# A change to a kernel

A Trainium2 kernel in Tile. Each change is traced through the code before it is run; then its result is given, and at the end why.

## The inputs

From the reference program:

~~~python
D_MODEL = 1024
BATCH = 1
SEQ = 256
DEPTH = 1
MEM_LEN = 256
HEAD_DIM = 64
LRU_WIDTH = D_MODEL // 2
LRU_BLOCKS = 8
LRU_BLOCK_W = LRU_WIDTH // LRU_BLOCKS
CONV_W = 4
LRU_C = 8.0
MOBA_HEADS = 4
MOBA_WIDTH = MOBA_HEADS * HEAD_DIM
MOBA_BLOCK = 256
MOBA_TOPK = 3
Q_CHUNK = 128
MEM_HEADS = 4
MEM_WIDTH = MEM_HEADS * HEAD_DIM
MIX_WIDTH = LRU_WIDTH + MOBA_WIDTH + MEM_WIDTH
IN_WIDTH = 2 * LRU_WIDTH + 3 * MOBA_WIDTH + MEM_WIDTH
D_FF = ((8 * D_MODEL // 3 + 127) // 128) * 128
NORM_EPS = 1e-6
kernel_name = "hymba_rglru_moba_memxattn_macaron"
_drawn_inputs = setup_inputs
def setup_inputs(seed: int = 0) -> dict:
    key = jax.random.key(seed)
    ks = jax.random.split(key, 24)
    def normal(k, shape, scale):
        return jax.random.normal(k, shape, jnp.float32) * scale
    def gain(k, n):
        return 1.0 + 0.02 * jax.random.normal(k, (DEPTH, n), jnp.float32)
    u = jax.random.uniform(ks[12], (DEPTH, LRU_WIDTH), jnp.float32, minval=0.9, maxval=0.999)
    a0 = u ** (1.0 / LRU_C)
    lam = jnp.log(a0) - jnp.log1p(-a0)
    return {
        "x": normal(ks[0], (BATCH, SEQ, D_MODEL), 1.0),
        "mem": normal(ks[1], (BATCH, MEM_LEN, D_MODEL), 1.0),
        "ffn1_norm": gain(ks[2], D_MODEL),
        "ffn1_w_in": normal(ks[3], (DEPTH, D_MODEL, 2 * D_FF), D_MODEL ** -0.5),
        "ffn1_w_out": normal(ks[4], (DEPTH, D_FF, D_MODEL), D_FF ** -0.5),
        "mix_norm": gain(ks[5], D_MODEL),
        "mem_norm": gain(ks[6], D_MODEL),
        "w_in": normal(ks[7], (DEPTH, D_MODEL, IN_WIDTH), D_MODEL ** -0.5),
        "lru_conv_w": normal(ks[8], (DEPTH, CONV_W, LRU_WIDTH), CONV_W ** -0.5),
        "lru_conv_b": normal(ks[9], (DEPTH, LRU_WIDTH), 0.01),
        "lru_a_w": normal(ks[10], (DEPTH, LRU_BLOCKS, LRU_BLOCK_W, LRU_BLOCK_W), LRU_BLOCK_W ** -0.5),
        "lru_a_b": normal(ks[11], (DEPTH, LRU_BLOCKS, LRU_BLOCK_W), 0.01),
        "lru_x_w": normal(ks[13], (DEPTH, LRU_BLOCKS, LRU_BLOCK_W, LRU_BLOCK_W), LRU_BLOCK_W ** -0.5),
        "lru_x_b": normal(ks[14], (DEPTH, LRU_BLOCKS, LRU_BLOCK_W), 0.01),
        "lru_lambda": lam,
        "moba_q_norm": gain(ks[15], HEAD_DIM),
        "moba_k_norm": gain(ks[16], HEAD_DIM),
        "mem_w_kv": normal(ks[17], (DEPTH, D_MODEL, 2 * MEM_WIDTH), D_MODEL ** -0.5),
        "mem_q_norm": gain(ks[18], HEAD_DIM),
        "mem_k_norm": gain(ks[19], HEAD_DIM),
        "w_out": normal(ks[20], (DEPTH, MIX_WIDTH, D_MODEL), MIX_WIDTH ** -0.5),
        "ffn2_norm": gain(ks[21], D_MODEL),
        "ffn2_w_in": normal(ks[22], (DEPTH, D_MODEL, 2 * D_FF), D_MODEL ** -0.5),
        "ffn2_w_out": normal(ks[23], (DEPTH, D_FF, D_MODEL), D_FF ** -0.5),
    }
def setup_inputs(seed=0):
    import zlib
    import numpy as np
    out = dict(_drawn_inputs(seed))
    spreads = {}
    factors = {'ffn1_norm': 6.277,
     'mix_norm': 6.405,
     'mem_norm': 8.0,
     'lru_conv_b': 9.424,
     'lru_a_b': 64.0,
     'lru_x_b': 55.219,
     'moba_q_norm': 8.0,
     'moba_k_norm': 8.0,
     'mem_q_norm': 8.0,
     'mem_k_norm': 8.0,
     'ffn2_norm': 21.656}
    for name, (base, spread) in spreads.items():
        noise = np.random.default_rng([zlib.crc32(name.encode()), seed]).standard_normal(out[name].shape)
        drawn = base * np.exp(spread * noise) if base else spread * noise
        out[name] = __import__('jax').numpy.asarray(drawn.astype(out[name].dtype))
    for name, factor in factors.items():
        out[name] = (out[name] * factor).astype(out[name].dtype)
    return out
~~~

## The kernel

This version passes the check below. Parts that the changes do not touch are left out, as marked.

~~~python
from contextlib import ExitStack, contextmanager
import concourse.bass as bass
import concourse.tile as tile
from concourse import mybir
from concourse._compat import with_exitstack
from concourse.masks import make_identity
F32 = mybir.dt.float32
F32R = mybir.dt.float32r
I32 = mybir.dt.int32
AF = mybir.ActivationFunctionType
OP = mybir.AluOpType
AX = mybir.AxisListType
P = 128
D = 1024
SEQ = 256
NT = SEQ // P
KT = D // P
DFF = 2816
FC = 256
NFC = DFF // FC
HD = 64
NH = 4
LRU = 512
CT = LRU // P
EPS = 1e-6
NEG = -1e30
RAW_BUFS = 3
HOOKS = (0, 6, 9)
# ... lines 29 to 38 stand in the diff
@with_exitstack
def hymba_layer(ctx, tc, x, mem, ffn1_norm, ffn1_w_in, ffn1_w_out, mix_norm, mem_norm, w_in,
                lru_conv_w, lru_conv_b, lru_a_w, lru_a_b, lru_x_w, lru_x_b, lru_lambda,
                moba_q_norm, moba_k_norm, mem_w_kv, mem_q_norm, mem_k_norm, w_out,
                ffn2_norm, ffn2_w_in, ffn2_w_out, out):
    nc = tc.nc
    pool = lambda name, bufs=1, **kw: ctx.enter_context(tc.tile_pool(name=name, bufs=bufs, **kw))
    cst = pool("cst")
    sm = pool("sm", 4)
# ... lines 48 to 50 left out
    hlp = pool("hl", HL_BUFS)
# ... lines 52 to 54 left out
    big = pool("big", 6)
    ps_h = pool("ps_h", 2, space=bass.MemoryType.PSUM)
    ps_t = pool("ps_t", 2, space=bass.MemoryType.PSUM)
    ps_o = pool("ps_o", 4, space=bass.MemoryType.PSUM)
    mm = nc.tensor.matmul
# ... lines 60 to 63 left out
    def in_order():
        traced = nc.cur_bb.bb.instructions
        at = len(traced)
        yield
        last = {}
        for i in traced[at:]:
            if i.engine in last:
                tc.add_manual_dep(i, last[i.engine], mybir.DependencyInfo(
                    mybir.DependencyClass.NoSync, mybir.DependencyReason.DATA), reason="in_order")
# ... lines 73 to 87 stand in the diff
        def load(self, part=None):
            if self.raw is None:
                self.raw = rawp.tile([P, 2048], F32, name="raw")
                self.todo = self.loads(self.raw)
            n = len(self.todo) if part is None else part
            for dst, src in self.todo[:n]:
                nc.sync.dma_start(dst, src)
            self.todo = self.todo[n:]
        def halve(self, i, ways=1, pool_ways=()):
            raw = self.raw[:, i * 1024:(i + 1) * 1024]
            hi = hlp.tile([P, 1024], F32R, name="whi")
            lo = hlp.tile([P, 1024], F32R, name="wlo")
            for w in range(ways):
                s = slice(w * 1024 // ways, (w + 1) * 1024 // ways)
                nc.scalar.activation(hi[:, s], raw[:, s], AF.Copy)
                sub = nc.gpsimd.tensor_sub if w in pool_ways else nc.vector.tensor_sub
                sub(lo[:, s], raw[:, s], hi[:, s].bitcast(F32))
                k = self.tiles // 2
                yield hi.rearrange("p (k n) -> p k n", k=k), lo.rearrange("p (k n) -> p k n", k=k)
    def finish(steps):
        for u in steps:
            pass
        return u
    def in_unit(w, c0s, width, k0, single=False):
        wv = w[0].rearrange("(k p) n -> p k n", p=P)
        def loads(raw):
            v = raw.rearrange("p (k s w) -> p k s w", k=4, w=width)
            if single:
                wide = wv.rearrange("p k (s n) -> p k s n", s=len(c0s))[:, :, :, c0s[0]:c0s[0] + width]
                return [(v[:, k], wide[:, k0 + k]) for k in range(4)]
            return [(v[:, :, s], wv[:, k0:k0 + 4, c0:c0 + width]) for s, c0 in enumerate(c0s)]
        return Unit(4, loads)
# ... lines 120 to 122 left out
    def split(dh, dl, src):
        nc.scalar.activation(dh, src, AF.Copy)
        nc.vector.tensor_sub(dl, src, dh.bitcast(F32))
    def rsqrt(ss, n, count, out):
        v = sm.tile([P, n], F32, name="var", tag="var")
        nc.gpsimd.tensor_scalar(v, ss, 1.0 / count, EPS, op0=OP.mult, op1=OP.add)
        nc.gpsimd.tensor_tensor(out, v, mhalf[:, :n], op=OP.pow)
    def row_scale(a, name):
        scr = cm.tile([P, D], mybir.dt.bfloat16, name="scr", tag="scr", bufs=1)
        ss = sm.tile([P, 1], F32, name="ss", tag="ss")
        nc.scalar.activation(scr, a, AF.Square, accum_out=ss)
# ... lines 134 to 138 left out
    def transposed_steps(a, g, t, pre, src_pool=None):
        pl = src_pool or xtp
        h = pl.tile([P, KT, P], F32R, name=f"{pre}h{t}", tag=f"xh{t}" if src_pool is None else "big")
        l = pl.tile([P, KT, P], F32R, name=f"{pre}l{t}", tag=f"xl{t}" if src_pool is None else "big")
        ps, ss = [], []
        for b in range(2):
            p = ps_t.tile([P, 4, P], F32, name="tp", tag="tp")
            ps.append(p)
            for k in range(4):
                nc.tensor.transpose(p[:, k, :], a[:, (4 * b + k) * P:(4 * b + k + 1) * P], ident)
            yield h, l
        for b in range(2):
            s = cm.tile([P, 4, P], F32, name="xg", tag="xg")
            ss.append(s)
            nc.vector.tensor_mul(s, ps[b], g[:, 4 * b:4 * b + 4, None].to_broadcast([P, 4, P]))
            yield h, l
        for b in range(2):
            nc.scalar.activation(h[:, 4 * b:4 * b + 4, :], ss[b], AF.Copy)
            yield h, l
        for b in range(2):
            ks = slice(4 * b, 4 * b + 4)
            nc.vector.tensor_sub(l[:, ks, :], ss[b], h[:, ks, :].bitcast(F32))
            yield h, l
    stream = []
    def project(units, xT, use, wide=False):
        hs = {}
        high, low = ((0, 0),), ((0, 1), (1, 0))
        def part(q):
            def go(u, ts=range(NT), parts=high + low):
                for t in ts:
                    if t not in hs:
                        hs[t] = (ps_o if wide else ps_h).tile([P, 512], F32, name="h", tag="o" if wide else "h")
                    x = xT()[t]
                    for k in range(2):
# ... lines 173 to 180 stand in the diff
    def ffn(xT, rs, w1, w2, first, done, hooks={}):
        st = {}
        def begin():
            st["cx"] = ExitStack()
            st["ff"] = st["cx"].enter_context(tc.tile_pool(name="ff", bufs=2))
            st["rh"], st["rr"] = [], []
            for t in range(NT):
                a = sm.tile([P, 1], F32, name="rh", tag="keep", bufs=16)
                nc.vector.tensor_scalar(a, rs[t], 0.5, None, op0=OP.mult)
                b = sm.tile([P, 1], F32, name="rr", tag="keep", bufs=16)
                nc.vector.tensor_mul(b, a, rs[t])
                st["rh"].append(a)
                st["rr"].append(b)
            st["o"] = [[None, None], [None, None]]
        def use(c):
            def go(t, h):
                if c == 0 and t == 0:
                    begin()
                ff = st["ff"]
                th = ff.tile([P, FC], F32, name="th", tag="th")
                nc.scalar.activation(th, h[:, :FC], AF.Tanh, scale=st["rh"][t])
                s1 = ff.tile([P, FC], F32, name="s1", tag="s1")
                nc.vector.scalar_tensor_tensor(s1, th, 1.0, h[:, :FC], op0=OP.add, op1=OP.mult)
                g = ff.tile([P, FC], F32, name="g", tag="g", bufs=3)
                nc.vector.scalar_tensor_tensor(g, h[:, FC:], st["rr"][t], s1, op0=OP.mult, op1=OP.mult)
                st["g", c, t] = g
                if c == 0 and t == 1:
                    turn(0)
            return go
        def turn(c):
            ff = st["ff"]
            p = ps_t.tile([P, 2, NT, P], F32, name="tp", tag="tp")
            for t in range(NT):
                for k in range(2):
                    nc.tensor.transpose(p[:, k, t, :], st["g", c, t][:, k * P:(k + 1) * P], ident)
            gh = ff.tile([P, 2, NT, P], F32R, name="gh", tag="gh")
            gl = ff.tile([P, 2, NT, P], F32R, name="gl", tag="gl")
            split(gh, gl, p)
            st["gT", c] = gh, gl
        def rows(c, k, t, hfs, u):
            gh, gl = st["gT", c]
            for hf in hfs:
                if c == k == 0:
                    st["o"][t][hf] = ps_o.tile([P, 512], F32, name="o", tag="o")
# ... lines 225 to 256 left out
    ident = cst.tile([P, P], F32, name="ident")
# ... lines 258 to 268 left out
        p = ps_t.tile([P, n], F32, name="tp", tag="tp")
# ... lines 270 to 273 left out
    cols = {}
# ... lines 275 to 280 left out
    def parameters():
        srcs = (("g2", mix_norm.rearrange("o (k p) -> (o k) p", p=P), KT),
# ... lines 283 to 286 left out
                ("cw", lru_conv_w.rearrange("o j (k p) -> (o j k) p", p=P), 4 * CT),
                ("ba", lru_a_b.rearrange("o (c s) d -> (o c) (s d)", s=2), CT),
                ("bx", lru_x_b.rearrange("o (c s) d -> (o c) (s d)", s=2), CT),
                ("nq", moba_q_norm, 1), ("nk", moba_k_norm, 1), ("nmq", mem_q_norm, 1), ("nmk", mem_k_norm, 1))
        n = sum(s[2] for s in srcs)
        rows = cst.tile([n, P], F32, name="prm")
        at = 0
        for name, src, k in srcs:
            if k > 1:
                nc.sync.dma_start(rows[at:at + k, :], src)
            else:
                for i in range(2):
                    nc.sync.dma_start(rows[at:at + 1, i * HD:(i + 1) * HD], src)
            cols[name] = slice(at, at + k)
            at += k
        pt = rows_T(rows, n, "prmT")
        for name in cols:
            cols[name] = pt[:, cols[name]]
        for name, w in (("wa", lru_a_w), ("wx", lru_x_w)):
            wt = cst.tile([P, CT, P], F32, name=name)
            nc.gpsimd.memset(wt, 0.0)
            for i in range(2):
                nc.sync.dma_start(wt[i * HD:(i + 1) * HD, :, i * HD:(i + 1) * HD],
                                    w[0].rearrange("(c s) i o -> s i c o", s=2)[i])
            cols[name] = wt
        for name in ("ba", "bx"):
# ... lines 313 to 318 stand in the diff
            cols[name] = h
        lam = cols["lam"]
        t0 = cst.tile([P, CT], F32, name="sp0")
        nc.scalar.activation(t0, lam, AF.Abs)
        e0 = cst.tile([P, CT], F32, name="sp1")
        nc.scalar.activation(e0, t0, AF.Exp, scale=-1.0)
        d0 = cst.tile([P, CT], F32, name="sp2")
        nc.vector.tensor_scalar(d0, e0, 2.0, None, op0=OP.add)
        nc.vector.reciprocal(d0, d0)
        y0 = cst.tile([P, CT], F32, name="sp3")
        nc.vector.tensor_mul(y0, e0, d0)
        y2 = cst.tile([P, CT], F32, name="sp4")
        nc.vector.tensor_mul(y2, y0, y0)
        acc = cst.tile([P, CT], F32, name="sp5")
        nc.vector.tensor_scalar(acc, y2, 1.0 / 17, None, op0=OP.mult)
        for m in (15, 13, 11, 9, 7, 5, 3):
            nc.vector.scalar_tensor_tensor(acc, acc, 1.0 / m, y2, op0=OP.add, op1=OP.mult)
        nc.vector.scalar_tensor_tensor(acc, acc, 1.0, y0, op0=OP.add, op1=OP.mult)
        nl = cst.tile([P, CT], F32, name="sp6")
        nc.vector.tensor_scalar(nl, lam, -1.0, 0.0, op0=OP.mult, op1=OP.max)
        sp2 = cst.tile([P, CT], F32, name="sp7")
        nc.vector.scalar_tensor_tensor(sp2, acc, 2.0, nl, op0=OP.mult, op1=OP.add)
        spm4 = cst.tile([P, CT], F32, name="sp8")
        nc.vector.tensor_scalar(spm4, sp2, -4.0, None, op0=OP.mult)
        nc.vector.tensor_scalar(sp2, sp2, 2.0, None, op0=OP.mult)
        cols["sp2"], cols["spm4"] = sp2, spm4
        dist = cm.tile([P, P], F32, name="dist", tag="xg")
        nc.gpsimd.iota(dist, pattern=[[-1, P]], base=0, channel_multiplier=1, allow_small_or_imprecise_dtypes=True)
        b_diag = cst.tile([P, NH, P], F32, name="b_diag")
        b_low = cst.tile([P, NH, P], F32, name="b_low")
        for i, h in enumerate(ORDER):
            slope = 2.0 ** (-8.0 * (h + 1) / NH)
            nc.gpsimd.tensor_scalar(b_low[:, i, :], dist, -slope, -slope * P, op0=OP.mult, op1=OP.add)
            nc.gpsimd.tensor_scalar(b_diag[:, i, :], dist, -slope, None, op0=OP.mult)
            nc.gpsimd.affine_select(out=b_diag[:, i, :], in_=b_diag[:, i, :], compare_op=OP.is_ge, fill=NEG,
                                    base=0, pattern=[[-1, P]], channel_multiplier=1)
        cols["b_diag"], cols["b_low"] = b_diag, b_low
    x1, xT1, r2 = [None, None], [None, None], [None, None]
    def after1(t, o):
        x1[t] = resp.tile([P, D], F32, name=f"xb{t}", tag="res")
        for hf in range(2):
            cs = slice(hf * 512, (hf + 1) * 512)
            nc.vector.scalar_tensor_tensor(x1[t][:, cs], o[hf], 0.5, xs[t][:, cs], op0=OP.mult, op1=OP.add)
        xT1[t] = transposed(x1[t], cols["g2"], t, "b")
        r2[t] = row_scale(x1[t], f"r2_{t}")
    mT, rm = [None, None], [None, None]
    def memory(t):
        a = resp.tile([P, D], F32, name=f"mem{t}", tag="res")
        nc.sync.dma_start(a, mem2d[t * P:(t + 1) * P, :])
        mT[t] = transposed(a, cols["gm"], t, "m", big)
        rm[t] = row_scale(a, f"rm_{t}")
    ffn(lambda: xT, r1, ffn1_w_in, ffn1_w_out, True, after1,
        {HOOKS[0]: lambda: later(parameters), HOOKS[1]: lambda: later(memory, 0), HOOKS[2]: lambda: later(memory, 1)})
    mix = ExitStack()
# ... lines 373 to 463 stand in the diff
        for c in range(CT):
# ... lines 465 to 607 stand in the diff
            for hf in hfs:
# ... lines 609 to 640 stand in the diff
        for hf in range(2):
            y = big.tile([P, 512], F32, name="fin", tag="big")
            cs = slice(hf * 512, (hf + 1) * 512)
            nc.vector.scalar_tensor_tensor(y, o[hf], 0.5, x2[t][:, cs], op0=OP.mult, op1=OP.add)
            nc.sync.dma_start(out2d[t * P:(t + 1) * P, cs], y)
    ffn(lambda: xT2, r3, ffn2_w_in, ffn2_w_out, False, after2)
    order = []
    for u, _, _ in stream:
        if u not in order:
            order.append(u)
    loaded = [0]
    def load_ahead(i):
        done = order.index(stream[i][0]) if i < len(stream) else len(order)
        while loaded[0] < min(len(order), done + RAW_BUFS):
            order[loaded[0]].load()
            loaded[0] += 1
    def start():
# ... lines 658 to 664 left out
        load_ahead(0)
        step = lambda g, n: [next(g) for _ in range(n)][-1]
        halves = [stream[i][0].halve(stream[i][1], 2, POOL[i]) for i in range(4)]
        go = [stream[i][2] for i in range(4)]
        early = cst.tile([P, 1], F32, name="early")
        nc.vector.memset(early, 0.0)
        nc.scalar.activation(early, early, AF.Tanh)
        g1 = rows_T(gr, KT, "g1")
        x0 = transposed_steps(xs[0], g1, 0, "a")
        x1_ = transposed_steps(xs[1], g1, 1, "a")
        us = [step(halves[0], 2)]
        xT[0] = step(x0, 5)
        go[0](us[0], (0,), ((0, 0),))
        step(x0, 3)
        step(x1_, 2)
        go[0](us[0], (0,), ((0, 1), (1, 0)))
        us.append(step(halves[1], 2))
        xT[1] = step(x1_, 2)
        go[1](us[1], (0,))
        step(x1_, 4)
        go[0](us[0], (1,))
        go[1](us[1], (1,))
        for i in (2, 3):
            us.append(step(halves[i], 2))
        go[2](us[2])
        for t in range(NT):
            r1[t] = row_scale(xs[t], f"r1_{t}")
        go[3](us[3])
# ... lines 693 to 707 stand in the diff
        "moba_q_norm", "moba_k_norm", "mem_w_kv", "mem_q_norm", "mem_k_norm", "w_out",
        "ffn2_norm", "ffn2_w_in", "ffn2_w_out"]
_OUT = ((1, SEQ, D), "float32")
def kernel(**inputs):
    import numpy as np
    import concourse.bacc as bacc
    from concourse.bass_utils import run_bass_kernel_spmd
    nc = bacc.Bacc("TRN2", target_bir_lowering=False, num_devices=1)
    arrays, args = {}, []
    for name in _INS:
        a = np.ascontiguousarray(inputs[name])
        arrays[f"in_{name}"] = a
        args.append(nc.dram_tensor(f"in_{name}", a.shape, mybir.dt.from_np(a.dtype), kind="ExternalInput").ap())
    o = nc.dram_tensor("out_0", _OUT[0], mybir.dt.from_np(np.dtype(_OUT[1])), kind="ExternalOutput").ap()
    with tile.TileContext(nc) as tc:
        hymba_layer(tc, *args, o)
    r = run_bass_kernel_spmd(nc, [arrays], core_ids=[0])
    return r.results[0]["out_0"]
~~~

## The check

Each version is built for the chip and then run in the instruction-level simulator with its race detector on. The run must end, and the outputs must be finite and agree with the reference within bounds. A version can fail by a data race, a semaphore race, a deadlock, NaN or inf, wrong values, a read of memory that it has not written, or a refusal by the build. The simulator fills memory that was never written with NaN and refuses most reads of bytes that still belong to an earlier tile. Tile gives a tile its slot at its first write; tiles of one tag take their slots in the order in which the code first writes them, while other ready work may be reordered; a deadlock over slots is found when the kernel is built.

## Change 1, to the kernel above

~~~diff
--- before.py
+++ after.py
@@ -29,10 +29,20 @@
 HL_BUFS = 7
 AHEAD = 3
 POOL = ((0, 1), (), (), ())
-PLAN = dict(mk0=7, mkT0=7, mk1=6, mkT1=5, lxT0=8, lxT1=9, conv0=8, conv1=8, conv2=9, conv3=9, gate_a=10, gate_x=10,
-            lru0=13, lru1=14, lru2=15, lru3=15, lru4=18, lru5=19, qkT0=11, qkT1=11, moba_s0=11, moba_s1=11, moba_y=17,
-            cT0=15, cT1=15, mem_s0=15, mem_s1=15, mem_y=17, out0=21, out1=21)
-WIDE = (0, 0, 0, 0, 0)
+PLAN = dict(
+    mk0=4.2, mk0_r=4.5, mk0_n=5.3, mk0_t=6, mk0_c=6.25, mk1=4.2, mk1_r=4.6, mk1_n=5.6, mk1_t=6.75, mk1_c=7, lx0=8.5,
+    lx0_c=8.75, lx1=9, lx1_c=9.25, conv0=9.5, conv1=10, gate_a=12, gate_a_r=12.2, gate_x=12.5, gate_x_r=12.8,
+    lead=17, rate=13.5, rate_d=14, decay=14.75, newton0=15.5, newton1=15.75, newton2=16, newton3=16.5, root=16.5,
+    drive=17.25, drive2=17.75, scan0=18.5, scan1=19, qk0=12, qk0_r=12.25, qk0_n=13.25, qk0_t=13.75, qk0_c=14,
+    qk1=12.4, qk1_r=12.75, qk1_n=13.75, qk1_t=14.25, qk1_c=14.5, sb0=14.75, sb0_m=15, sb0_e=15.5, sb1=15,
+    sb1_m=15.5, sb1_e=16, vc0=16, vc0_r=16.25, vc0_n=17, vc0_t=17.5, vc0_c=17.75, vc1=16.5, vc1_r=16.75, vc1_n=17.5,
+    vc1_t=18, vc1_c=18.25, sc0=18.5, sc0_m=18.75, sc0_e=19.2, sc1=19, sc1_m=19.25, sc1_e=19.75, yb_p0=16.75,
+    yb_p1=17, yb_p2=17.5, yb_p3=18, yb_c0=17, yb_c1=17.25, yb_c2=17.75, yb_c3=18.25, yb_y0=17.5, yb_y1=17.75,
+    yb_y2=18.25, yb_y3=18.75, yb_n=19, yb_t=19.5, yb_s=19.6, yc_p0=21, yc_p1=21.75, yc_p2=22, yc_p3=22.25,
+    yc_c0=21.2, yc_c1=21.9, yc_c2=22.2, yc_c3=22.5, yc_y0=21.8, yc_y1=22.2, yc_y2=22.5, yc_y3=22.8, yc_n=22.9,
+    yc_t=23.4, yc_s=23.6, g0=19.9, g0_t=20, g0_m=20.3, out0=20.5, out0_m=20.7, g1=20.4, g1_t=20.6, g1_m=20.9,
+    out1=21.25, out1_m=21.4)
+SPLIT = [n - 6 for n in range(28)]
 ORDER = (0, 2, 1, 3)
 GELU_C = 0.7978845608028654
 GELU_K = 0.044715
@@ -73,15 +83,16 @@
             last[i.engine] = i.name
     now, marks, tasks = [0], {}, []
     def at(name, fn, *args):
-        step = marks["kv"] + PLAN[name]
-        if step <= now[0]:
-            fn(*args)
-        else:
-            tasks.append((step, fn, args))
+        tasks.append((marks["kv"] + PLAN[name], fn, args))
     def run_tasks():
-        for task in sorted((t for t in tasks if t[0] <= now[0]), key=lambda t: t[0]):
+        while due := [t for t in tasks if t[0] <= now[0]]:
+            task = min(due, key=lambda t: t[0])
             tasks.remove(task)
             task[1](*task[2])
+    def between(steps):
+        if marks.get("mixer"):
+            now[0] += steps
+            run_tasks()
     class Unit:
         def __init__(self, tiles, loads):
             self.tiles, self.loads, self.raw = tiles, loads, None
@@ -173,8 +184,9 @@
                         for i, j in parts:
                             mm(hs[t], lhsT=x[i][:, 2 * q + k, :], rhs=u[j][:, k, :],
                                start=q == k == i == j == 0, stop=q == 3 and k == 1 and i == 1)
-                    if q == 3:
-                        use(t, hs[t])
+                        if q == 3 and k == 1:
+                            use(t, hs[t])
+                        between(0.25)
             return go
         for q in range(4):
             stream.append((units[q // 2], q % 2, part(q)))
@@ -313,6 +325,9 @@
             h = cst.tile([P, CT], F32, name=name + "h")
             nc.vector.tensor_scalar(h, cols[name], 0.5, None, op0=OP.mult)
             cols[name + "h"] = h
+        h = cst.tile([P, CT], F32, name="ban")
+        nc.vector.tensor_scalar(h, cols["ba"], -1.0, None, op0=OP.mult)
+        cols["ban"] = h
         for name, q, k in (("gb", "nq", "nk"), ("gc", "nmq", "nmk")):
             h = cst.tile([P, 1], F32, name=name)
             nc.vector.scalar_tensor_tensor(h, cols[q], 0.125, cols[k], op0=OP.mult, op1=OP.mult)
@@ -373,91 +388,111 @@
     L = {}
     def heads_T(name, src, n, dsts):
         wk = L["wk"]
-        s3 = src.rearrange("p (h d) -> p h d", d=HD)
         sq = wk.tile([P, n, HD], F32, name="hsq", tag=f"hsq{n}")
-        nc.scalar.activation(sq, s3, AF.Square)
+        nc.scalar.activation(sq, src, AF.Square)
         ss = sm.tile([P, n], F32, name="hss", tag="hss")
-        nc.vector.tensor_reduce(ss, sq, axis=AX.X, op=OP.add)
         r = sm.tile([P, n], F32, name="hr", tag="hr")
-        rsqrt(ss, n, HD, r)
-        nc.vector.tensor_mul(sq, s3, r[:, :, None].to_broadcast([P, n, HD]))
-        at(name, turn_heads, sq.rearrange("p h d -> p (h d)"), n, dsts)
-    def turn_heads(qf, n, dsts):
-        p = ps_t.tile([P, n // 2, P], F32, name="tp", tag="tp")
-        for j in range(n // 2):
-            nc.tensor.transpose(p[:, j, :], qf[:, j * P:(j + 1) * P], ident)
-        for i, (dst, gain) in enumerate(dsts):
-            if gain is None:
-                nc.scalar.activation(dst, p[:, 2 * i:2 * i + 2, :], AF.Copy)
-            else:
-                nc.scalar.activation(dst, p[:, 2 * i:2 * i + 2, :], AF.Copy, scale=gain[:, 0:1])
+        def reduce():
+            nc.vector.tensor_reduce(ss, sq, axis=AX.X, op=OP.add)
+            rsqrt(ss, n, HD, r)
+            at(name + "_n", norm)
+        def norm():
+            nc.vector.tensor_mul(sq, src, r[:, :, None].to_broadcast([P, n, HD]))
+            at(name + "_t", turn)
+        def turn():
+            p = ps_t.tile([P, n // 2, P], F32, name="tp", tag="tp")
+            for j in range(n // 2):
+                nc.tensor.transpose(p[:, j, :], sq[:, 2 * j:2 * j + 2, :].rearrange("p h d -> p (h d)"), ident)
+            at(name + "_c", copy, p)
+        def copy(p):
+            for i, (dst, gain) in enumerate(dsts):
+                if gain is None:
+                    nc.scalar.activation(dst, p[:, 2 * i:2 * i + 2, :], AF.Copy)
+                else:
+                    nc.scalar.activation(dst, p[:, 2 * i:2 * i + 2, :], AF.Copy, scale=gain[:, 0:1])
+        at(name + "_r", reduce)
     def evac(h, r, name, tag="ev", bufs=3):
         e = L["wk"].tile([P, 512], F32, name=name, tag=tag, bufs=bufs)
         nc.scalar.activation(e, h, AF.Copy, scale=r)
+        return e
+    def evac_heads(h, r, name, t):
+        e = L["wk"].tile([P, 2 * NH, HD + 1], F32, name=f"{name}{t}", tag=name, bufs=2)
+        nc.gpsimd.memset(e[:, :, HD:], 1.0)
+        nc.scalar.activation(e[:, :, :HD], h.rearrange("p (h d) -> p h d", d=HD), AF.Copy, scale=r)
         return e
     def use_kv(t, h):
         if t == 0:
             L["wk"] = mix.enter_context(tc.tile_pool(name="mx", bufs=2))
             L["mkT"] = L["wk"].tile([P, 2, SEQ], F32, name="mkT", tag="mkT", bufs=1)
             L["mv"] = []
-        e = evac(h, rm[t], f"mkv{t}", tag="mkv", bufs=2)
-        at(f"mk{t}", heads_T, f"mkT{t}", e[:, :256], NH, [(L["mkT"][:, :, t * P:(t + 1) * P], None)])
-        L["mv"].append(e[:, 256:])
+        e = evac_heads(h, rm[t], "mkv", t)
+        at(f"mk{t}", heads_T, f"mk{t}", e[:, :NH, :HD], NH, [(L["mkT"][:, :, t * P:(t + 1) * P], None)])
+        L["mv"].append(e[:, NH:, :])
     marks["kv"] = len(stream)
-    project([in_unit(mem_w_kv, (0,), 512, k0) for k0 in (0, 4)], lambda: mT, use_kv, wide=WIDE[0])
-    def mix_in(c0, use, wide):
-        project([in_unit(w_in, (c0,), 512, k0) for k0 in (0, 4)], lambda: xT1, use, wide=wide)
+    project([in_unit(mem_w_kv, (0,), 512, k0) for k0 in (0, 4)], lambda: mT, use_kv, wide=False)
+    def mix_in(c0, use):
+        project([in_unit(w_in, (c0,), 512, k0) for k0 in (0, 4)], lambda: xT1, use)
     def use_x(t, h):
         if t == 0:
             xc = L["xc"] = xcp.tile([P, CT, 3 + SEQ], F32, name="xc")
             nc.gpsimd.memset(xc[:, :, 0:3], 0.0)
         e = evac(h, r2[t], f"lx{t}")
-        at(f"lxT{t}", turn_x, t, e)
+        at(f"lx{t}", turn_x, t, e)
     def turn_x(t, e):
-        xc = L["xc"]
         p = ps_t.tile([P, CT, P], F32, name="tp", tag="tp")
         for c in range(CT):
             nc.tensor.transpose(p[:, c, :], e[:, c * P:(c + 1) * P], ident)
-        nc.scalar.activation(xc[:, :, 3 + t * P:3 + (t + 1) * P], p, AF.Copy)
+        at(f"lx{t}_c", copy_x, t, p)
+    def copy_x(t, p):
+        nc.scalar.activation(L["xc"][:, :, 3 + t * P:3 + (t + 1) * P], p, AF.Copy)
         if t == 1:
-            for c in range(CT):
-                at(f"conv{c}", conv, c)
+            at("conv0", conv, (0, 1))
+            at("conv1", conv, (2, 3))
             at("gate_a", gates, "a")
             at("gate_x", gates, "x")
-    def conv(c):
+    def conv(cs):
         xc, cw, cb = L["xc"], cols["cw"], cols["cb"]
-        if c == 0:
+        if cs[0] == 0:
             L["xb"] = big.tile([P, CT, SEQ], F32, name="xb", tag="big")
-        xb = L["xb"][:, c, :]
-        nc.vector.tensor_scalar(xb, xc[:, c, 3:3 + SEQ], cw[:, 3 * CT + c:3 * CT + c + 1], cb[:, c:c + 1],
-                                op0=OP.mult, op1=OP.add)
+        xb = L["xb"]
+        for c in cs:
+            nc.vector.tensor_scalar(xb[:, c, :], xc[:, c, 3:3 + SEQ], cw[:, 3 * CT + c:3 * CT + c + 1], cb[:, c:c + 1],
+                                    op0=OP.mult, op1=OP.add)
         for j in (2, 1, 0):
-            nc.vector.scalar_tensor_tensor(xb, xc[:, c, j:j + SEQ], cw[:, j * CT + c:j * CT + c + 1], xb,
-                                           op0=OP.mult, op1=OP.add)
+            for c in cs:
+                nc.vector.scalar_tensor_tensor(xb[:, c, :], xc[:, c, j:j + SEQ], cw[:, j * CT + c:j * CT + c + 1],
+                                               xb[:, c, :], op0=OP.mult, op1=OP.add)
     def gates(name):
         xb = L["xb"]
         if name == "a":
             L["er"] = big.tile([P, CT, SEQ], F32, name="er", tag="big")
         g = L["t" + name] = big.tile([P, CT, SEQ], F32, name="t" + name, tag="big")
-        w, b, bh = cols["w" + name], cols["b" + name], cols["b" + name + "h"]
+        w, bh = cols["w" + name], cols["b" + name + "h"]
+        ps = []
         for half in range(2):
             p = ps_o.tile([P, 2, SEQ], F32, name="gp", tag="o")
             for j in range(2):
                 c = 2 * half + j
                 mm(p[:, j, :], lhsT=w[:, c, :], rhs=xb[:, c, :], start=True, stop=True)
-            for j in range(2):
-                c = 2 * half + j
-                nc.scalar.activation(g[:, c, :], p[:, j, :], AF.Tanh, scale=0.5, bias=bh[:, c:c + 1])
+            ps.append(p)
+        def read():
+            for c in range(CT):
+                p = ps[c // 2][:, c % 2, :]
+                nc.scalar.activation(g[:, c, :], p, AF.Tanh, scale=0.5, bias=bh[:, c:c + 1])
                 if name == "a":
-                    nc.vector.tensor_scalar(L["er"][:, c, :], p[:, j, :], b[:, c:c + 1], 0.0, op0=OP.add, op1=OP.min)
-        if name == "x":
-            for n, fn in enumerate((rate, decay, decay2, drive, drive2, scan)):
-                at(f"lru{n}", fn)
+                    nc.scalar.activation(L["er"][:, c, :], p, AF.Relu, scale=-1.0, bias=cols["ban"][:, c:c + 1])
+            if name == "x":
+                at("rate", rate)
+                at("lead", lead)
+        at(f"gate_{name}_r", read)
     def rate():
         er, ta = L["er"], L["ta"]
-        nc.scalar.activation(er, er, AF.Exp)
+        nc.scalar.activation(er, er, AF.Exp, scale=-1.0)
         nc.scalar.activation(ta, ta, AF.Abs)
-        nc.vector.scalar_tensor_tensor(ta, ta, 1.0, er, op0=OP.add, op1=OP.mult)
+        at("rate_d", rate2)
+    def rate2():
+        nc.vector.scalar_tensor_tensor(L["ta"], L["ta"], 1.0, L["er"], op0=OP.add, op1=OP.mult)
+        at("decay", decay)
     def decay():
         ta = L["ta"]
         th = L["th"] = big.tile([P, CT, SEQ], F32, name="lth", tag="big")
@@ -465,143 +500,174 @@
             nc.scalar.activation(th[:, c, :], ta[:, c, :], AF.Tanh, scale=cols["sp2"][:, c:c + 1])
         for c in range(CT):
             nc.scalar.activation(ta[:, c, :], ta[:, c, :], AF.Exp, scale=cols["spm4"][:, c:c + 1])
-    def decay2():
+        at("newton0", newton, 0)
+    def newton(n):
         ea, th = L["ta"], L["th"]
-        m = L["m"] = big.tile([P, CT, SEQ], F32, name="lm", tag="big")
-        nc.vector.tensor_scalar(ea, ea, 1.0, None, op0=OP.add)
-        nc.vector.scalar_tensor_tensor(m, th, 1.0, ea, op0=OP.add, op1=OP.mult)
-        nc.vector.scalar_tensor_tensor(m, m, 4.0, ea, op0=OP.subtract, op1=OP.mult)
+        if n == 0:
+            L["m"] = big.tile([P, CT, SEQ], F32, name="lm", tag="big")
+            nc.vector.tensor_scalar(ea, ea, 1.0, None, op0=OP.add)
+        m = L["m"]
+        if n == 1:
+            nc.vector.scalar_tensor_tensor(m, th, 1.0, ea, op0=OP.add, op1=OP.mult)
+            at("root", root)
+        if n == 2:
+            nc.vector.scalar_tensor_tensor(m, m, 4.0, ea, op0=OP.subtract, op1=OP.mult)
+        if n == 3:
+            nc.vector.tensor_scalar(ea, m, -0.5, -1.0, op0=OP.mult, op1=OP.add)
+            at("drive", drive)
+            return
+        at(f"newton{n + 1}", newton, n + 1)
+    def root():
+        nc.scalar.activation(L["th"], L["th"], AF.Sqrt)
+        L["rooted"] = True
+    def lead():
+        nc.vector.scalar_tensor_tensor(L["tx"], L["tx"], 1.0, L["xb"], op0=OP.add, op1=OP.mult)
+        L["led"] = True
     def drive():
-        ea, th, m, tx = L["ta"], L["th"], L["m"], L["tx"]
-        nc.vector.tensor_scalar(ea, m, -0.5, -1.0, op0=OP.mult, op1=OP.add)
-        nc.scalar.activation(th, th, AF.Sqrt)
-        nc.vector.scalar_tensor_tensor(tx, tx, 1.0, L["xb"], op0=OP.add, op1=OP.mult)
-    def drive2():
-        th, m, tx = L["th"], L["m"], L["tx"]
+        assert L["rooted"] and L["led"]
+        th, m = L["th"], L["m"]
         nc.vector.scalar_tensor_tensor(m, m, -0.25, th, op0=OP.mult, op1=OP.mult)
         nc.vector.memset(m[:, :, 0:1], 0.5)
-        nc.vector.tensor_mul(m, m, tx)
-    def scan():
+        at("drive2", drive2)
+    def drive2():
+        nc.vector.tensor_mul(L["m"], L["m"], L["tx"])
+        at("scan0", scan, (0, 1))
+        at("scan1", scan, (2, 3))
+    def scan(cs):
         hl = L["hl"] = L["xc"][:, :, 3:]
-        for c in range(CT):
+        for c in cs:
             nc.vector.tensor_tensor_scan(hl[:, c, :], L["ta"][:, c, :], L["m"][:, c, :], 0.0, op0=OP.mult, op1=OP.add)
-    mix_in(0, use_x, WIDE[1])
-    def softmax_rows(s, w, from_psum):
+    mix_in(0, use_x)
+    def exps(pr, s, nm):
+        for h in range(NH):
+            nc.scalar.activation(pr[:, h, :], s[h // 2][:, h % 2, :] if s else pr[:, h, :], AF.Exp, bias=nm[:, h:h + 1])
+    def scores(name, t, q, k, w, masked):
+        pr = L["wk"].tile([P, NH, w], F32, name="pr", tag="pr", bufs=3)
         nm = sm.tile([P, NH], F32, name="nm", tag="nm")
-        sums = sm.tile([P, NH], F32, name="sums", tag="sums")
-        if from_psum:
-            pr = L["wk"].tile([P, NH, w], F32, name="pr", tag="pr", bufs=3)
-            for j in range(2):
-                nc.vector.tensor_reduce(nm[:, 2 * j:2 * j + 2], s[j], axis=AX.X, op=OP.max, negate=True)
-        else:
-            pr = s
-            nc.vector.tensor_reduce(nm, s, axis=AX.X, op=OP.max, negate=True)
-        for h in range(NH):
-            i = s[h // 2][:, h % 2, :] if from_psum else s[:, h, :]
-            nc.scalar.activation(pr[:, h, :], i, AF.Exp, bias=nm[:, h:h + 1], accum_out=sums[:, h:h + 1])
-        rs = sm.tile([P, NH], F32, name="rsum", tag="rsum", bufs=8)
-        nc.vector.reciprocal(rs, sums)
-        return pr, rs
-    def moba_scores(t):
-        w = (t + 1) * P
-        pr = L["wk"].tile([P, NH, w], F32, name="pr", tag="pr", bufs=3)
+        ss = []
         for i in range(2):
             s = ps_o.tile([P, 2, w], F32, name="s", tag="o")
             rows = slice(i * HD, (i + 1) * HD)
             for j in range(2):
-                mm(s[:, j, :], lhsT=L["qT"][rows, j, t * P:(t + 1) * P], rhs=L["kT"][rows, j, :w], start=True, stop=True)
-            hs = slice(2 * i, 2 * i + 2)
-            if t:
-                nc.vector.tensor_add(pr[:, hs, :P], s[:, :, :P], cols["b_low"][:, hs, :])
-            nc.vector.tensor_add(pr[:, hs, t * P:], s[:, :, t * P:], cols["b_diag"][:, hs, :])
-        L["pb"].append(softmax_rows(pr, w, False))
-    def mem_scores(t):
-        ss = []
-        for i in range(2):
-            s = ps_o.tile([P, 2, SEQ], F32, name="s", tag="o")
-            rows = slice(i * HD, (i + 1) * HD)
-            for j in range(2):
-                mm(s[:, j, :], lhsT=L["cT"][rows, j, t * P:(t + 1) * P], rhs=L["mkT"][rows, j, :], start=True, stop=True)
+                mm(s[:, j, :], lhsT=L[q][rows, j, t * P:(t + 1) * P], rhs=L[k][rows, j, :w], start=True, stop=True)
             ss.append(s)
-        L["pc"].append(softmax_rows(ss, SEQ, True))
-    def attend(pr, v, causal, name):
-        pr, v = L[pr], L[v]
+        def highest():
+            for i, s in enumerate(ss):
+                hs = slice(2 * i, 2 * i + 2)
+                if masked and t:
+                    nc.vector.tensor_add(pr[:, hs, :P], s[:, :, :P], cols["b_low"][:, hs, :])
+                if masked:
+                    nc.vector.tensor_add(pr[:, hs, t * P:], s[:, :, t * P:], cols["b_diag"][:, hs, :])
+                else:
+                    nc.vector.tensor_reduce(nm[:, hs], s, axis=AX.X, op=OP.max, negate=True)
+            if masked:
+                nc.vector.tensor_reduce(nm, pr, axis=AX.X, op=OP.max, negate=True)
+            at(f"{name}{t}_e", raised)
+        def raised():
+            exps(pr, None if masked else ss, nm)
+            L[name].append(pr)
+        at(f"{name}{t}_m", highest)
+    def attend(name, pr, v, causal, y_pool, y_tag):
         wk = L["wk"]
-        ys = [ps_o.tile([P, NH, HD], F32, name="y", tag="o") for _ in range(NT)]
-        for x in range(NH):
-            h = ORDER[x]
+        pT, ys, done = {}, [], []
+        def turn(x):
+            assert len(L[pr]) == NT
             p = ps_t.tile([P, NT, NT, P], F32, name="tp", tag="tp")
             for t in range(NT):
                 for k in range(t + 1 if causal else NT):
-                    nc.tensor.transpose(p[:, t, k, :], pr[t][0][:, x, k * P:(k + 1) * P], ident)
-            pT = wk.tile([P, NT, NT, P], F32, name="pT", tag="pT")
+                    nc.tensor.transpose(p[:, t, k, :], L[pr][t][:, x, k * P:(k + 1) * P], ident)
+            at(f"{name}_c{x}", copy, x, p)
+        def copy(x, p):
+            o = pT[x] = wk.tile([P, NT, NT, P], F32, name="pT", tag="pT")
             if causal:
-                nc.scalar.activation(pT[:, 0, 0, :], p[:, 0, 0, :], AF.Copy)
-                nc.scalar.activation(pT[:, 1], p[:, 1], AF.Copy)
+                nc.scalar.activation(o[:, 0, 0, :], p[:, 0, 0, :], AF.Copy)
+                nc.scalar.activation(o[:, 1], p[:, 1], AF.Copy)
             else:
-                nc.scalar.activation(pT, p, AF.Copy)
+                nc.scalar.activation(o, p, AF.Copy)
+            at(f"{name}_y{x}", product, x)
+        def product(x):
+            if not ys:
+                ys.extend(y_pool.tile([P, NH, HD + 1], F32, name="y", tag=y_tag) for _ in range(NT))
             for t in range(NT):
                 n = t + 1 if causal else NT
                 for k in range(n):
-                    mm(ys[t][:, x, :], lhsT=pT[:, t, k, :], rhs=v[k][:, h * HD:(h + 1) * HD], start=k == 0, stop=k == n - 1)
-        yy = big.tile([P, 2, 2, SEQ], F32R, name=name, tag="big")
-        yh, yl = yy[:, 0], yy[:, 1]
-        p = ps_t.tile([P, 2, SEQ], F32, name="tp", tag="tp")
-        for t in range(NT):
-            y = wk.tile([P, 2, 2, HD], F32, name="yn", tag=f"hsq{NH}")
-            nc.vector.tensor_mul(y.rearrange("p j i d -> p i j d"), ys[t].rearrange("p (i j) d -> p i j d", i=2),
-                                 pr[t][1].rearrange("p (i j) -> p i j", i=2)[:, :, :, None].to_broadcast([P, 2, 2, HD]))
-            for j in range(2):
-                nc.tensor.transpose(p[:, j, t * P:(t + 1) * P], y[:, j].rearrange("p i d -> p (i d)"), ident)
-        split(yh, yl, p)
-        L[name] = yh, yl
+                    mm(ys[t][:, x, :], lhsT=pT[x][:, t, k, :], rhs=L[v][k][:, ORDER[x], :], start=k == 0, stop=k == n - 1)
+            done.append(x)
+            if len(done) == NH:
+                at(f"{name}_n", end)
+        def end():
+            yn = []
+            for t in range(NT):
+                rs = sm.tile([P, NH, 1], F32, name="rsum", tag="rsum", bufs=8)
+                nc.vector.reciprocal(rs, ys[t][:, :, HD:])
+                y = wk.tile([P, 2, 2, HD], F32, name="yn", tag=f"hsq{NH}")
+                nc.vector.tensor_mul(y.rearrange("p j i d -> p i j d"),
+                                     ys[t][:, :, :HD].rearrange("p (i j) d -> p i j d", i=2),
+                                     rs.rearrange("p (i j) o -> p i j o", i=2).to_broadcast([P, 2, 2, HD]))
+                yn.append(y)
+            at(f"{name}_t", turn_y, yn)
+        def turn_y(yn):
+            p = ps_t.tile([P, 2, SEQ], F32, name="tp", tag="tp")
+            for t in range(NT):
+                for j in range(2):
+                    nc.tensor.transpose(p[:, j, t * P:(t + 1) * P], yn[t][:, j].rearrange("p i d -> p (i d)"), ident)
+            at(f"{name}_s", parts, p)
+        def parts(p):
+            yy = big.tile([P, 2, 2, SEQ], F32R, name=name, tag="big")
+            split(yy[:, 0], yy[:, 1], p)
+            L[name] = yy[:, 0], yy[:, 1]
+        for x in range(NH):
+            at(f"{name}_p{x}", turn, x)
     def use_qk(t, h):
         if t == 0:
             L["qT"] = L["wk"].tile([P, 2, SEQ], F32, name="qT", tag="qT", bufs=1)
             L["kT"] = L["wk"].tile([P, 2, SEQ], F32, name="kT", tag="kT", bufs=1)
-            L["pb"] = []
-        e = evac(h, r2[t], f"qk{t}")
+            L["sb"] = []
+        e = evac(h, r2[t], f"qk{t}").rearrange("p (h d) -> p h d", d=HD)
         ts_ = slice(t * P, (t + 1) * P)
-        heads_T(f"qkT{t}", e, 2 * NH, [(L["qT"][:, :, ts_], cols["gb"]), (L["kT"][:, :, ts_], None)])
-        at(f"moba_s{t}", moba_scores, t)
-    mix_in(2 * LRU, use_qk, WIDE[2])
+        at(f"qk{t}", heads_T, f"qk{t}", e, 2 * NH, [(L["qT"][:, :, ts_], cols["gb"]), (L["kT"][:, :, ts_], None)])
+        at(f"sb{t}", scores, "sb", t, "qT", "kT", (t + 1) * P, True)
+    mix_in(2 * LRU, use_qk)
     def use_vc(t, h):
         if t == 0:
             L["cT"] = L["wk"].tile([P, 2, SEQ], F32, name="cT", tag="cT", bufs=1)
-            L["v"], L["pc"] = [], []
-        e = evac(h, r2[t], f"vc{t}", tag="vc", bufs=2)
-        L["v"].append(e[:, :256])
-        heads_T(f"cT{t}", e[:, 256:], NH, [(L["cT"][:, :, t * P:(t + 1) * P], cols["gc"])])
-        at(f"mem_s{t}", mem_scores, t)
+            L["v"], L["sc"] = [], []
+        e = evac_heads(h, r2[t], "vc", t)
+        L["v"].append(e[:, :NH, :])
+        at(f"vc{t}", heads_T, f"vc{t}", e[:, NH:, :HD], NH, [(L["cT"][:, :, t * P:(t + 1) * P], cols["gc"])])
+        at(f"sc{t}", scores, "sc", t, "cT", "mkT", SEQ, False)
         if t == 1:
-            at("moba_y", attend, "pb", "v", True, "yb")
-            at("mem_y", attend, "pc", "mv", False, "yc")
-    mix_in(2 * LRU + 512, use_vc, WIDE[3])
+            attend("yb", "sb", "v", True, ps_o, "o")
+            attend("yc", "sc", "mv", False, ps_h, "h")
+    mix_in(2 * LRU + 512, use_vc)
     def use_g(t, h):
         wk = L["wk"]
-        if t == 0:
-            L["gy"] = []
         e = evac(h, r2[t], f"lg{t}", tag="lg", bufs=2)
         sq = wk.tile([P, LRU], F32, name="gsq", tag="ev", bufs=3)
         nc.scalar.activation(sq, h, AF.Square, scale=r2[t])
-        nc.vector.scalar_tensor_tensor(sq, sq, 1.0 / GELU_K, e, op0=OP.add, op1=OP.mult)
-        nc.scalar.activation(sq, sq, AF.Tanh, scale=GELU_C * GELU_K)
-        nc.vector.scalar_tensor_tensor(e, sq, 1.0, e, op0=OP.add, op1=OP.mult)
-        L["gy"].append(e)
-        if t == 1:
-            at("out0", lru_out, 0)
-            at("out1", lru_out, 1)
-    def lru_out(t):
-        if t == 0:
-            L["ya"] = [big.tile([P, CT, SEQ], F32R, name=f"ya{i}", tag="big") for i in range(2)]
-        ts_ = slice(t * P, (t + 1) * P)
-        p = ps_t.tile([P, CT, P], F32, name="tp", tag="tp")
-        for c in range(CT):
-            nc.tensor.transpose(p[:, c, :], L["gy"][t][:, c * P:(c + 1) * P], ident)
-        ya = L["wk"].tile([P, CT, P], F32, name="ya", tag="ev", bufs=3)
-        nc.vector.scalar_tensor_tensor(ya, p, 0.5, L["hl"][:, :, ts_], op0=OP.mult, op1=OP.mult)
-        split(L["ya"][0][:, :, ts_], L["ya"][1][:, :, ts_], ya)
-    mix_in(LRU, use_g, WIDE[4])
+        def cube():
+            nc.vector.scalar_tensor_tensor(sq, sq, 1.0 / GELU_K, e, op0=OP.add, op1=OP.mult)
+            at(f"g{t}_t", tanh)
+        def tanh():
+            nc.scalar.activation(sq, sq, AF.Tanh, scale=GELU_C * GELU_K)
+            at(f"g{t}_m", product)
+        def product():
+            nc.vector.scalar_tensor_tensor(e, sq, 1.0, e, op0=OP.add, op1=OP.mult)
+            at(f"out{t}", turn)
+        def turn():
+            p = ps_t.tile([P, CT, P], F32, name="tp", tag="tp")
+            for c in range(CT):
+                nc.tensor.transpose(p[:, c, :], e[:, c * P:(c + 1) * P], ident)
+            at(f"out{t}_m", gate, p)
+        def gate(p):
+            if "ya" not in L:
+                L["ya"] = [big.tile([P, CT, SEQ], F32R, name=f"ya{i}", tag="big") for i in range(2)]
+            ts_ = slice(t * P, (t + 1) * P)
+            ya = wk.tile([P, CT, P], F32, name="ya", tag="ev", bufs=3)
+            nc.vector.scalar_tensor_tensor(ya, p, 0.5, L["hl"][:, :, ts_], op0=OP.mult, op1=OP.mult)
+            split(L["ya"][0][:, :, ts_], L["ya"][1][:, :, ts_], ya)
+        at(f"g{t}", cube)
+    mix_in(LRU, use_g)
     x2, xT2, r3 = [None, None], [None, None], [None, None]
     def out_rows(y, k, t, hfs, u, first, last):
         for i, parts in ((0, (0, 1)), (1, (0,))):
@@ -609,32 +675,37 @@
                 for j in parts:
                     mm(L["o"][t][hf], lhsT=y[i][:, k, t * P:(t + 1) * P], rhs=u[j][:, 0, hf * 512:(hf + 1) * 512],
                        start=first and i == j == 0, stop=last and i == 1)
-    def out_att(name, k, first):
+    def out_part(name, k, first):
         def go(u):
-            if first and k == 0:
+            if first:
                 L["o"] = [[ps_o.tile([P, 512], F32, name="o", tag="o") for _ in range(2)] for _ in range(NT)]
             for t in range(NT):
-                out_rows(L[name], k, t, (0, 1), u, first and k == 0, False)
+                out_rows(L[name], k, t, (0, 1), u, first, False)
+                between(0.5)
         return go
     held = []
-    def out_lru(k):
+    def out_held(name, k):
         def go(u):
-            held.append(u)
-            if k < 3:
+            held.append((name, k, u))
+            if len(held) < 4:
                 return
+            now[0] = marks["kv"] + 24
+            run_tasks()
             for t in range(NT):
                 x2[t] = resp.tile([P, D], F32, name=f"xd{t}", tag="res")
                 for hf in range(2):
-                    for i in range(4):
-                        out_rows(L["ya"], i, t, (hf,), held[i], False, i == 3)
+                    for n, (y, i, w) in enumerate(held):
+                        out_rows(L[y], i, t, (hf,), w, False, n == 3)
                     cs = slice(hf * 512, (hf + 1) * 512)
                     nc.vector.tensor_add(x2[t][:, cs], L["o"][t][hf], x1[t][:, cs])
                 xT2[t] = transposed(x2[t], cols["g3"], t, "c")
                 r3[t] = row_scale(x2[t], f"r3_{t}")
             mix.close()
         return go
-    for r0, fns in ((512, [out_att("yb", k, True) for k in range(2)]), (768, [out_att("yc", k, False) for k in range(2)]),
-                    (0, [out_lru(0), out_lru(1)]), (256, [out_lru(2), out_lru(3)])):
+    for r0, fns in ((512, [out_part("yb", k, k == 0) for k in range(2)]),
+                    (0, [out_part("ya", k, False) for k in range(2)]),
+                    (256, [out_held("ya", k) for k in (2, 3)]),
+                    (768, [out_held("yc", k) for k in range(2)])):
         unit = out_unit(w_out, r0)
         stream.extend((unit, k, fn) for k, fn in enumerate(fns))
     def after2(t, o):
@@ -693,15 +764,29 @@
         return us
     with in_order():
         ready = start()
+    def split_next():
+        u, half, _ = stream[len(ready)]
+        ready.append(finish(u.halve(half)))
+        load_ahead(len(ready))
+    order_kept = ExitStack()
     for i, (_, _, consume) in enumerate(stream):
-        while len(ready) < min(len(stream), i + 1 + AHEAD):
-            u, half, _ = stream[len(ready)]
-            ready.append(finish(u.halve(half)))
-            load_ahead(len(ready))
+        step = i - marks["kv"]
+        if step == 0:
+            marks["mixer"] = True
+            order_kept.enter_context(in_order())
+            tasks.extend((i + p, split_next, ()) for p in sorted(SPLIT)[len(ready) - i:])
         now[0] = i
+        if step >= 0:
+            run_tasks()
+        while len(ready) < (min(len(stream), i + 1 + AHEAD) if step < 0 or step > 27 else 0):
+            split_next()
+        while step < 0 and len(ready) < marks["kv"] + sum(p <= step for p in SPLIT):
+            split_next()
         if i > 3:
             consume(ready[i])
-        run_tasks()
+        if step == 27:
+            order_kept.close()
+            marks["mixer"] = False
         ready[i] = None
 _INS = ["x", "mem", "ffn1_norm", "ffn1_w_in", "ffn1_w_out", "mix_norm", "mem_norm", "w_in",
         "lru_conv_w", "lru_conv_b", "lru_a_w", "lru_a_b", "lru_x_w", "lru_x_b", "lru_lambda",
~~~

### Trace

1. Hunks in order.
   - Constants: `PLAN` gets fractional times, and `SPLIT` runs -6..21.
   - Scheduler: `at` always queues, `run_tasks` loops, and `between` advances time.
   - `project`: `use` is called at q==3, k==1, then `between(0.25)`.
   - `ban` constant.
   - `heads_T`, `evac_heads` (65-wide heads, ones column), conv, gates, LRU chain.
   - Scores and `attend`: `ys` is [P,4,65], with yc in `ps_h`.
   - `use_g` chain.
   - Output order yb, ya, ya, yc with `out_held`.
   - Main loop: `in_order` over steps 0..27, with splits as tasks.

2. Step numbering. kv is 0-3, x 4-7, qk 8-11, vc 12-15, g 16-19. Output is 20-21 (yb), 22-23 (ya 0,1), 24-25 (ya 2,3), 26-27 (yc). `project` calls `between` 2x2 times, 0.25 each, so 1 per step. `out_part` adds 0.5 twice. Every name passed to `at` has a key: the `_r/_n/_t/_c` families, `newton0..3`, `yb_/yc_ p,c,y,n,t,s`, `g`, `out`.

3. Does the weight split overrun `HL_BUFS = 7`? At step -1, `sum(p <= -1)` is 6, so kv+6 halves are ready and kv-1..kv+5 are live: 7, an FFN1 hold aside. At step 0, `sorted(SPLIT)[len(ready) - i:]` drops six and queues p=0..21, 22 tasks; 6+22=28. The task at n runs in the last `between` of step n-1 or at the start of step n, after step n-1's matmuls are traced, so live is n..n+6 = 7. Splits end at 21 and the held weights lie at 24-27. At 28 the old loop resumes with `len(ready) == i`. An FFN1 hold before step 0, if the unseen lines have one, is outside `in_order`. Raw buffers: `load_ahead(len(ready))` loads only units from the next one to split onward, three of them, so earlier raw tiles already have their readers traced.

4. Can `in_order` deadlock over PSUM? Inside it, a slot wait is dangerous only if the release is traced later and sits behind the blocked write, or behind work that needs the blocked write or is queued behind it.
   - `tp` (2 slots), turn/copy times: mk 6/6.25, 6.75/7; lx 8.5/8.75, 9/9.25; qk 13.75/14, 14.25/14.5; yb_p0 16.75/17, p1 17/17.25; vc0 with p2 17.5/17.75; vc1 with p3 18/18.25; yb_t 19.5/19.6; out0 20.5/20.7; yc_p0 21/21.2; out1 21.25/21.4; then 21.75/21.9, 22/22.2, 22.25/22.5 and 23.4/23.6. Tasks go by planned time, so there are never more than two.
   - `o` (4 slots): gp 12-12.2 and 12.5-12.8; sb0 14.75-15, sb1 15-15.5; ys 17.5-19; sc0 18.5-19.2; sc1 at 19.

5. At 19 there is a tie: `sc1` was appended near 15.75 and `yb_n` at 18.75. `min` returns the first, so sc1's matmul is traced while two ys and two sc0 tiles hold all four slots. Does this close a cycle? The release is `end` on VectorE: `reciprocal` and `tensor_mul`, traced after sc1. These need products up to 18.75, `rsum`, and two `hsq4` slots whose vc readers are the PE transposes at 17.5 and 18. Vector work ahead of them is the split at 19, scan1 and sc0_m, none reading sc1. TensorE merely waits for VectorE; there is no cycle. The four `L["o"]` tiles at 20 follow sc1_e at 19.75.

6. `ps_h`: g's tiles are last read in `use_g` at step 19, by `evac` and Square. yc's ys arrive at 21.8 and end at 22.9; FFN2 starts at 28. 4x65 floats are 1040 bytes, inside one 2 KiB bank. Do head groups clear each other? The Trainium skill's PSUM page says a first matmul clears bits across the bank, not data. Each head and t finishes its k loop before the next start, so no open sum is lost.

7. SBUF slots.
   - `big` (6): the memory tiles end at step 3. xb, ta, er, tx, th, m are then exactly six. Last reads: er 14, xb 17, th 17.25, tx 17.75, ta and m at scan1 19. yb (19.6), ya pair (20.7) and yc (23.6) come later.
   - `pr` (3): sc1 at 19.75 takes sb0's slot, last read by yb_p3 at 18.
   - `pT` (2): c2 17.75 follows y0 17.5, c3 18.25 follows y1 17.75; yc: c2 22.2 after 21.8, c3 22.5 after y1 22.2.
   - `ev` (3): lx turned by 9, qk normalised by 13.75, gsq at 19, ya at 20.7 and 21.4 with gsq0 ended at 20.3.
   - Growth: mkv and vc go from 2048 to 2080 bytes, four buffers, 128 bytes, plus a tiny `ban`, while `sums` goes. A total cannot be formed.

8. Reads before writes. qT/kT are copied by 14.5 before sb1 at 15; sb0 reads only t=0 columns, copied at 14. cT is copied by 18.25 before sc0 at 18.5. `assert len(L[pr]) == NT`: sb1_e 16 precedes yb_p0 16.75; sc1_e precedes 21. Root 16.5 and lead 17 precede drive 17.25. hl by 19 precedes 20.7. `L["ya"]` is complete by 21.5, before 22. yc_s at 23.6 runs by the end of step 23. The ones column is written by the GpSimd memset `e[:, :, HD:]`, in SBUF. Causal copies skip the unwritten [0,1] block.

9. Is the arithmetic kept? er = relu(-p-ba) is -min(p+ba,0), and Exp with scale -1 restores the old value. The newton stages read th before `root` overwrites it, and ea gets -0.5m-1 after the second m. Softmax is now divided by the ones-column sum, mathematically the same. `reciprocal` and `tensor_mul` each take one PSUM input, as the skill's PSUM page allows.

10. Output: start only for yb k=0, stop at `n == 3` in the held yc. Row origins 512, 0, 256, 768 match y indices 0-1, 0-1, 2-3, 0-1. Setting `now[0]` back to kv+24 at step 27 finds no task left. `transposed` at 27 uses two `tp` and two `xg` tiles as `start` does under `in_order`, where both muls also precede the subs.

11. What `later` does is in lines left out; the shown code gives it no reliance on `run_tasks` before step 0. Pool open and close inside `in_order` add no visible ordering conflict.

12. Weighing: no certain fault was met. The riskiest new access is sc1's write to `o` with four slots held; it is closed by `nc.vector.tensor_mul` in `end`, which needs nothing from sc1. The forecast is a pass, with residual risk in unseen lines and the dense ordering.

Verdict before the run: it passes the check (chance of passing: 77 in 100).

### Result

The version deadlocked.

~~~text
DeadlockException: Deadlock detected!
Tile whi_417 (needed by I-419, InstActivation from kernel.py::113) is waiting for a slot of tag 'whi' (without tag= or offset=, a tile's tag is its name) of pool 'hl' (bufs=7); all of that tag's slots are held by whi_381, whi_385, whi_391, whi_395, whi_402, whi_406, whi_413.
Tile h_1010 (needed by I-1011, InstMatmult from kernel.py::185) is waiting for a slot of tag 'h' (without tag= or offset=, a tile's tag is its name) of pool 'ps_h' (bufs=2); all of that tag's slots are held by h_1003, h_915.
Tile g_968 (needed by I-969, InstTensorScalarPtr from kernel.py::217) is waiting for a slot of tag 'g' (without tag= or offset=, a tile's tag is its name) of pool 'ff' (bufs=3); all of that tag's slots are held by g_861, g_873, g_956.
Tile raw_421 (needed by I-422, InstDMACopy from kernel.py::105) is waiting for a slot of tag 'raw' (without tag= or offset=, a tile's tag is its name) of pool 'raw' (bufs=3); all of that tag's slots are held by raw_389, raw_399, raw_410.
If the tiles on a line above must be live at the same time, raise bufs= for their tag or give some of them another tag.
  line 807, in kernel: with tile.TileContext(nc) as tc:
~~~

## Trying a fix

The message shows `whi_417` refused by seven held `whi` slots; `h_1010`, `g_968` and `raw_421` are stuck too. Instructions I-419 and I-422 are numbered far before I-969 and I-1011: weight splits were traced long before FFN1's consumers. The line `while step < 0 and len(ready) < marks["kv"] + sum(p <= step for p in SPLIT)` does that. `SPLIT` begins at -6, so below step -6 the sum is 0 and the bound is all of `marks["kv"]`: at `i = 0` every FFN1 half is split. Trace step 3 tried only step -1. How the h and g waits close the cycle likely rests on left-out lines. The repair must restore FFN1's `AHEAD` bound. Removing this loop does so; the slice of `sorted(SPLIT)` still queues every half not yet split.

~~~diff
--- before.py
+++ after.py
@@ -781,6 +781,4 @@
         while len(ready) < (min(len(stream), i + 1 + AHEAD) if step < 0 or step > 27 else 0):
             split_next()
-        while step < 0 and len(ready) < marks["kv"] + sum(p <= step for p in SPLIT):
-            split_next()
         if i > 3:
             consume(ready[i])
~~~

FFN1 returns to `i + 1 + AHEAD`, four live halves plus any held ones. At step 0 `len(ready) - i` is 3, so 25 tasks remain, p = -3 to 21, and 3 + 25 = 28. Four run before the first mixer matmul, making seven live halves, with every FFN1 reader already traced. No space is added. The remaining risk is a second deadlock inside `in_order`; a pass is more likely. Chance of passing: 71 in 100.

The patched version passed the check.

The run confirms that the removed loop caused the deadlock; how the `h` and `g` waits close stays a guess at left-out lines, and nothing was run on a chip. The patch cures the fault for the check, taking back one part of the change: during steps -6 to -1 splitting no longer runs three halves further ahead. Those three, and the one for step 0, are split at step 0.

## Why change 1 failed

The deciding rule comes from `HL_BUFS = 7`: halves split before their first consumer is traced may hold at most seven slots, and the next one waits for a reader that comes later in the code. Such a wait is not yet a deadlock, since Tile may order other ready work past it: `g_956`, numbered far after I-419, already holds a slot. It becomes one where that reader is itself held up, as the stuck `h_1010` and `g_968` suggest. Before the change, the bound `i + 1 + AHEAD` moved with `i`, so FFN1 had four halves from the current one on. The added bound rested on `marks["kv"]`, which does not move.

On a chip. The build stops while the instructions are being ordered, so no program exists and nothing reaches a chip.

The trace in hindsight. Step 3 went wrong. It quoted the sum only at step -1, found 6, and concluded seven live, which holds for steps -6 to -1, any held half aside. It never took the first trip, `i` = 0, where the test reads `len(ready) < marks["kv"]`. `NFC` is 11 and each chunk's `project` appends four entries, so that bound is at least 44 against 7 slots. The check to make was to run `i` = 0 with `len(ready)` = 4.

Its raw-buffer claim, that earlier raw tiles have their readers traced, holds, but those readers write `whi`, whose seven slots are all held. Step 5 found no cycle in the tie at 19, and the patched version passed with that tie in place. Step 12 took sc1's write to `o` for the riskiest new access and forecast a pass; the fault lay in the splits of step 3.

To carry over. When a prefetch loop's bound is a base plus a count that starts at a set step, evaluate it at the first iteration, where the count is zero, and compare the items traced before their first consumer with the tag's slots.
